# A change to a kernel

A Trainium2 kernel in raw Bass for eight cores. Each change is traced through the code before it is run; then its result is given, and at the end why.

## The inputs

From the reference program:

~~~python
D_MODEL = 1024
BATCH = 1
SEQ = 1024
DEPTH = 1
D_MIX = D_MODEL
CONV_WIDTH = D_MIX // 2
CONV_K = 3
ATTN_HEADS = 8
HEAD_DIM = 64
ATTN_WIDTH = ATTN_HEADS * HEAD_DIM
IDX_HEADS = 8
IDX_DIM = 64
TOPK_MAX = 256
Q_BLOCK = 128
GROUP_DIM = 64
N_GROUPS = D_MIX // GROUP_DIM
NORM_EPS = 1e-6
NEG_INF = -1e30
IN_SPLIT_SIZES = (CONV_WIDTH, CONV_WIDTH, CONV_WIDTH, CONV_WIDTH,
                  ATTN_WIDTH, ATTN_WIDTH, ATTN_WIDTH, ATTN_WIDTH,
                  IDX_HEADS * IDX_DIM, IDX_DIM, IDX_HEADS)
IN_COLS = sum(IN_SPLIT_SIZES)
kernel_name = "hybrid_shortconv_dsa_alibi_adaln"
_drawn_inputs = setup_inputs
def setup_inputs(seed: int = 0) -> dict:
    key = jax.random.key(seed)
    ks = jax.random.split(key, 12)
    f32 = jnp.float32
    x = jax.random.normal(ks[0], (BATCH, SEQ, D_MODEL), f32)
    c = jax.random.normal(ks[1], (BATCH, D_MODEL), f32)
    w_ada = jax.random.normal(ks[2], (DEPTH, D_MODEL, 3 * D_MODEL), f32) * (0.5 * D_MODEL ** -0.5)
    b_ada = jax.random.normal(ks[3], (DEPTH, 3 * D_MODEL), f32) * 0.02
    w_in = jax.random.normal(ks[4], (DEPTH, D_MODEL, IN_COLS), f32) * (D_MODEL ** -0.5)
    conv_w = jax.random.normal(ks[5], (DEPTH, CONV_K, CONV_WIDTH), f32) * (CONV_K ** -0.5)
    conv_b = jax.random.normal(ks[6], (DEPTH, CONV_WIDTH), f32) * 0.02
    idx_k_gain = 1.0 + 0.02 * jax.random.normal(ks[7], (DEPTH, IDX_DIM), f32)
    idx_k_bias = 0.02 * jax.random.normal(ks[8], (DEPTH, IDX_DIM), f32)
    mix_norm_gain = 1.0 + 0.02 * jax.random.normal(ks[9], (DEPTH, D_MIX), f32)
    w_out = jax.random.normal(ks[10], (DEPTH, D_MIX, D_MODEL), f32) * (D_MIX ** -0.5)
    final_gain = 1.0 + 0.02 * jax.random.normal(ks[11], (D_MODEL,), f32)
    return {"x": x, "c": c, "w_ada": w_ada, "b_ada": b_ada, "w_in": w_in,
            "conv_w": conv_w, "conv_b": conv_b, "idx_k_gain": idx_k_gain,
            "idx_k_bias": idx_k_bias, "mix_norm_gain": mix_norm_gain,
            "w_out": w_out, "final_gain": final_gain}
def setup_inputs(seed=0):
    import zlib
    import numpy as np
    out = dict(_drawn_inputs(seed))
    spreads = {}
    factors = {'conv_b': 8.0,
     'idx_k_gain': 4.777,
     'idx_k_bias': 5.523,
     'mix_norm_gain': 8.0,
     'final_gain': 2.824}
    for name, (base, spread) in spreads.items():
        noise = np.random.default_rng([zlib.crc32(name.encode()), seed]).standard_normal(out[name].shape)
        drawn = base * np.exp(spread * noise) if base else spread * noise
        out[name] = __import__('jax').numpy.asarray(drawn.astype(out[name].dtype))
    for name, factor in factors.items():
        out[name] = (out[name] * factor).astype(out[name].dtype)
    return out
~~~

## The kernel

This version passes the check below. Parts that the changes do not touch are left out, as marked.

~~~python
from contextlib import ExitStack
import concourse.bass as bass
from concourse import mybir
CORES = 8
P = 128
S = 1024
DM = 1024
KT = DM // P
NT = S // P
HALF = 512
HD = 64
HEADS = 8
# ... lines 13 to 25 left out
COL = {"cb": 0, "cc": 512, "cx": 1024, "cz": 1536, "q": 2048, "k": 2560, "v": 3072, "az": 3584, "qi": 4096}
# ... lines 27 to 37 left out
STREAM = (["k0", "k1"] + [f"qi{i}" for i in range(4)] + ["k3"]
          + [f"{n}{i}" for n in ("az", "cz", "cb", "q", "g") for i in range(4)]
          + [n for t in range(CT) for n in (f"cc{t}", f"cx{t}")]
          + [f"g{i}" for i in range(4, KT)] + [f"wo{i}" for i in (0, 1, 2, 3, 4, 7)])
APART = ["wo5", "wo6"]
PLACE = {n: i for i, n in enumerate(STREAM + APART)}
SPLIT = {n: i for i, n in enumerate([n for n in STREAM if n[0] not in "gw"] + [f"wo{i}" for i in range(KT)])}
USED = {n: i for i, n in enumerate(["k0", "k1"] + [f"qi{i}" for i in range(4)] + ["k2"] + list(SPLIT)[6:])}
TAKEN = {1: 0, 0: 1, 2: 2, 3: 3}
def build(nc, xt, xo, vecs, w_ki, w_ada, w_v, w_k2, stream, gate_bias, fgain_in, out):
    with ExitStack() as ctx:
# ... lines 49 to 52 left out
        def sem(name):
            return ctx.enter_context(nc.semaphore(name))
# ... lines 55 to 63 left out
        k_raw, k_sq, z_k, ki_s, qi2, qi_raw, _, over_first = region(
            ("k_raw", [P, S], F32), ("k_sq", [P, NT, HD], F32), ("z_k", [P, NT, HD], F32), ("ki_s", [P, S], F32R),
            ("qi2", [P, PAIRS, 2, 2, P], F32R), ("qi_raw", [P, S], F32), ("before_over", [P, S], F32),
            ("over_first", [P, S], BF16))
# ... lines 68 to 87 left out
        over, c_b = region(("over", [P, S], BF16), ("c_b", [P, HALF], F32))
        sb("region_r", [P, S], F32)
        score = sb("score", [P, S], F32)
        (silu_row,) = region(("silu_row", [P, S], F32))
# ... lines 92 to 132 left out
        ps_l = ps("ps_l", [P, 2, S])
# ... lines 134 to 157 left out
        mod_made = sem("mod_made")
# ... lines 159 to 229 left out
        y_high = sem("y_high")
        y_low = sem("y_low")
        out_mm = sem("out_mm")
        out_added = sem("out_added")
        fin_squared = sem("fin_squared")
        fin_base = sem("fin_base")
        fin_root = sem("fin_root")
        gain_done = sem("gain_done")
        out_done = sem("out_done")
# ... lines 239 to 244 stand in the diff
        own_made = sem("own_made")
        own_high = sem("own_high")
        own_low = sem("own_low")
        k_raw_made = sem("k_raw_made")
        k_scaled = sem("k_scaled")
        ki_bias_mm = sem("ki_bias_mm")
        ki_bias = sem("ki_bias")
        shift_high = sem("shift_high")
        shift_low = sem("shift_low")
# ... lines 254 to 279 left out
        def bank_of_k(c):
            return (in_halves(ps_l[:, 1, :]), ps_p[:], ps_m[:], in_halves(ps_l[:, 1, :]))[c]
        def bank_of_score(i):
            return in_halves(ps_l[:, 0, :]) if i % 2 else ps_p[:]
# ... lines 284 to 291 left out
        def bank_of_v(t):
            return ps_m[:, t, :] if t < 2 else ps_l[:, (t - 2) % 4 // 2, cols(t % 2)]
        def doubled(t):
            return t.rearrange("p (g c n) -> p g c n", c=2, n=HD)
        def ki_parts(a):
            return ps_l[:, 0, :].rearrange("p (t a n) -> p t a n", t=NT, a=2)[:, :, a, :]
# ... lines 298 to 305 left out
        def _(sp):
            sp.dma_start(vec[:], vecs).then_inc(vec_in, 16)
            def load_x(kt):
                sp.dma_start(x_in[:, kt, :], xt[:, kt, :]).then_inc(x_loaded[kt], 16)
            def load(name):
                i = PLACE[name]
                if i >= SLOTS:
                    before = STREAM[i - SLOTS]
                    if before in SPLIT:
                        sp.wait_ge(w_used, USED[before] + 1)
                    else:
                        sp.wait_ge(gate_added, int(before[1:]) + 1)
                sp.dma_start(ring_raw[:, i % SLOTS, :], stream[i]).then_inc(w_loaded[i % SLOTS], 16)
            def load_ada(a, kt):
                if a == 1:
                    sp.wait_ge(mod_made, kt + 1)
                sp.dma_start(ada[:, kt, :], w_ada[a, kt]).then_inc(ada_in[kt], 16)
# ... lines 323 to 335 stand in the diff
            for kt in range(KT):
                load_ada(1, kt)
            for i in range(4):
                load(f"qi{i}")
            load("k3")
            for i in range(4):
                sp.wait_ge(mod_made, KT + i + 1)
                sp.dma_start(wv_raw[:, 2 * i:2 * i + 2, :], w_v[:, 2 * i:2 * i + 2, :]).then_inc(v_in[i], 16)
            for name in STREAM[PLACE["k3"] + 1:]:
# ... lines 345 to 347 left out
                if name == "cx2":
# ... lines 349 to 357 left out
                load(name)
# ... lines 359 to 364 left out
        def _(pool):
# ... lines 366 to 384 left out
            def slab_low(name):
                pool.wait_ge(w_high, SPLIT[name] + 1)
                G.tensor_tensor(part(ring_lo, name), part(ring_raw, name), part(ring_hi, name).bitcast(F32),
                                ALU.subtract).then_inc(w_low, 1)
# ... lines 389 to 391 left out
            slab_low("k0")
            G.tensor_tensor(wi_cat[:, :, HEADS:], wki_raw[:, :, HD:KIW], wi_cat[:, :, 0:HEADS].bitcast(F32),
                            ALU.subtract).then_inc(ki_w_low, 1)
            for h in range(HEADS):
                G.memset(head_scale[:, h:h + 1], ATT_SCALE / SLOPE[h])
            for i in range(BITS):
                G.memset(bits[:, i:i + 1], 1 << (BITS - 1 - i))
            G.memset(bits[:, BITS:BITS + 1], 0)
            slab_low("k1")
            link(G.iota(score[:], pattern=[[1, S]], base=0, channel_multiplier=0, allow_small_or_imprecise_dtypes=True))
            pool.wait_ge(vec_in, 16)
# ... lines 403 to 409 stand in the diff
            for i in range(4):
                pool.wait_ge(wv_high, i + 1)
# ... lines 412 to 418 stand in the diff
            pool.wait_ge(v_mm, NT // 2)
# ... lines 420 to 425 stand in the diff
                if k > 0:
                    pool.wait_ge(gate_added, k)
                G.tensor_tensor(gate_part, gate_part, part(ring_raw, f"g{k}", k=2, n=HALF), ALU.add).then_inc(gate_added, 1)
            def conv_product(t):
                pool.wait_ge(conv_copied, t + 1)
                G.tensor_tensor(conv_in[:, t % 2, :, 0, :], conv_in[:, t % 2, :, 0, :], conv_in[:, t % 2, :, 1, :],
                                ALU.add).then_inc(conv_added, 1)
                pool.wait_ge(conv_added, t + 1)
                G.tensor_tensor(u[:, t * CW:(t + 1) * CW], conv_in[:, t % 2, 0, 0, :], conv_in[:, t % 2, 1, 0, :],
                                ALU.mult).then_inc(u_made, 1)
                pool.wait_ge(u_made, t + 1)
                before = u[:, t * CW:t * CW + HALO]
                G.tensor_scalar(before, before, own[:, 1:2], 0.0, ALU.mult, ALU.add).then_inc(u_clear, 1)
            def conv_taps(t):
                pool.wait_ge(u_clear, t + 1)
                pool.wait_ge(conv_first, t + 1)
                for j in range(2):
                    n = 2 * t + j
                    if n > 0:
                        pool.wait_ge(conv_tap, n)
                    tap = V_CW + j * CT + t
                    G.tensor_scalar(tap_out, u[:, t * CW + j:t * CW + j + P], vec[:, tap:tap + 1], 0.0, ALU.mult,
                                    ALU.add).then_inc(conv_scaled, 1)
# ... lines 449 to 463 stand in the diff
            for i in range(KT):
                slab_low(f"wo{i}")
        @block.scalar
        def _(act):
            A = nc.scalar
            act.wait_ge(vec_in, 16)
            A.activation(silu_c[:, 0, :], vec[:, V_C:V_C + KT], ACT.Tanh, scale=0.5).then_inc(silu_tanh, 1)
            def square(kt):
                act.wait_ge(x_loaded[kt], 16)
                if kt >= 4:
                    act.wait_ge(x_summed, kt - 3)
                A.activation(sq[:, sq_slot(kt), :], x_in[:, kt, :], ACT.Square).then_inc(x_sq, 1)
            def scaled_high(kt):
                act.wait_ge(mod_made, kt + 1)
                A.activation(h_hi[:, kt, :], x_in[:, kt, :], ACT.Copy, scale=mod[:, 0, kt:kt + 1]).then_inc(h_high, 1)
            def slab_high(name):
                act.wait_ge(*loaded(name))
                A.activation(part(ring_hi, name), part(ring_raw, name), ACT.Copy).then_inc(w_high, 1)
            act.wait_ge(const_step, 1)
            A.activation(tiny[:, 0:1], eps[:], ACT.Sqrt)
            square(0)
            act.wait_ge(silu_spread, 1)
            A.activation(in_halves(silu_row[:]), ps_m[:], ACT.Copy).then_inc(silu_saved, 1)
            scaled_high(0)
# ... lines 488 to 502 stand in the diff
            A.activation(root[:, 0, :], ps_m[:, 0, 0:NT], ACT.Sqrt, scale=1.0 / DM, bias=eps[:, 0:1]).then_inc(r_root, 1)
            act.wait_ge(r_spread, 1)
            A.activation(in_halves(r_all[:]), ps_m[:], ACT.Copy).then_inc(r_copied, 1)
            def keys_high(c):
                act.wait_ge(k_scaled, TAKEN[c] + 1)
                for e in range(2):
                    A.activation(key_view(c, e, True), bank_of_k(c)[rows_of(e), :, :], ACT.Copy).then_inc(k_high, 1)
            def own_shifted(kt):
                if kt == 0:
                    act.wait_ge(own_scaled, 1)
                act.wait_ge(mod_made, KT + kt + 1)
                A.activation(h_raw[:, kt, 0, :], h_raw[:, kt, 0, :], ACT.Identity, scale=mod[:, 0, kt:kt + 1],
                             bias=mod[:, 1, kt:kt + 1]).then_inc(own_made, 1)
            def turned_high(dst, src, turned, done):
                for half in range(2):
                    act.wait_ge(turned, half + 1)
                    A.activation(dst[:, 2 * half:2 * half + 2, :, 0, :], two_pairs(src, half), ACT.Copy).then_inc(done, 1)
            def values_weight_high(i):
                act.wait_ge(v_in[i], 16)
# ... lines 522 to 530 stand in the diff
            A.activation(h_own[:, :, 1, :], h_raw[:, :, 0, :], ACT.Copy).then_inc(own_high, 1)
# ... lines 532 to 539 stand in the diff
            slab_high("qi3")
            act.wait_ge(ki_var, 1)
            A.activation(root_k[:, 0, :], kvar[:], ACT.Sqrt, scale=1.0 / HD, bias=eps[:, 0:1]).then_inc(ki_root, 1)
            keys_high(0)
            slab_high("k3")
            values_weight_high(0)
            values_weight_high(1)
            act.wait_ge(ki_turned, 1)
            for half in range(2):
                A.activation(ki_s[0:HD, cols(half)], ps_l[0:HD, 0, cols(half)], ACT.Identity,
                             bias=vec[0:HD, V_KB:V_KB + 1]).then_inc(ki_high, 1)
            act.wait_ge(w_used, USED["qi3"] + 1)
            A.activation(doubled(qi_raw[:]), groups(ps_p[:, 0, :]).unsqueeze(2).to_broadcast([P, HEADS, 2, HD]),
                         ACT.Copy).then_inc(qi_copied, 1)
            values_weight_high(2)
            turned_high(qi2, ps_p, qi_turned, qi_high)
            for i in range(HEADS):
                act.wait_ge(scored, i + 1)
                A.activation(bank_of_score(i), bank_of_score(i), ACT.Relu).then_inc(relu_done, 1)
                if i == 1:
                    values_weight_high(3)
                if i == 3:
                    slab_high("az0")
                if i == 5:
                    slab_high("az1")
            keys_high(2)
            slab_high("az2")
            slab_high("az3")
            def value_high(t):
# ... lines 569 to 571 left out
                A.activation(v_s[:, t, :, 0:HD], groups(bank_of_v(t)), ACT.Copy, scale=root[:, 1, t:t + 1]).then_inc(v_high, 1)
            def gate_tanh(j, last):
                act.wait_ge(w_used, USED[last] + 1)
                A.activation(z_gate[:, j, :], ps_m[:, j, :], ACT.Tanh, scale=0.5).then_inc(z_tanh, 1)
            def gate_slab(k):
                act.wait_ge(*loaded(f"g{k}"))
                A.activation(part(ring_raw, f"g{k}"), part(ring_raw, f"g{k}"), ACT.Copy,
                             scale=silu_c[:, 2, k:k + 1]).then_inc(gate_scaled, 1)
            slab_high("cz0")
# ... lines 581 to 583 left out
            slab_high("cz1")
            slab_high("cz2")
            gate_tanh(0, "az3")
            slab_high("cz3")
            slab_high("cb0")
            value_high(2)
            slab_high("cb1")
            slab_high("cb2")
            gate_tanh(1, "cz3")
            slab_high("cb3")
            slab_high("q0")
            value_high(3)
            slab_high("q1")
            slab_high("q2")
            act.wait_ge(w_used, USED["cb3"] + 1)
# ... lines 599 to 608 stand in the diff
            slab_high("cc1")
            value_high(6)
            act.wait_ge(bv_summed, 1)
            A.activation(b_v2[0:2, :], ps_p[0:2, 0, :], ACT.Copy).then_inc(bv_taken, 1)
            slab_high("cx1")
            slab_high("cc2")
            value_high(7)
            turned_high(q2, ps_m, q_turned, q_high)
            act.wait_ge(bv_spread, 1)
            A.activation(b_v, ps_p[:, 1, :], ACT.Copy).then_inc(bv_copied, 1)
            def softmax_exp(h):
                act.wait_ge(masked, h + 1)
                A.activation(logit[:, h % 2, :], logit[:, h % 2, :], ACT.Exp, scale=-1.0, bias=neg_max[:, h:h + 1],
                             accum_out=w_sum[:, h:h + 1]).then_inc(exp_done, 1)
            def conv_copy(t):
                act.wait_ge(w_used, USED[f"cx{t}"] + 1)
                if t >= 2:
# ... lines 626 to 634 stand in the diff
                    act.wait_ge(p_turned, 2 * h + half + 1)
                    if h >= 2:
                        act.wait_ge(pv_done, h - 1)
                    A.activation(pt[:, h % 2, 0, cols(half)], ps_l[:, 1, cols(half)], ACT.Copy).then_inc(pt_high, 1)
            def mixed_high(n, first, last, bank):
                act.wait_ge(y_turned, n + 1)
                for kt in range(first, last):
                    A.activation(yt_hi[:, kt, :], bank[:, (kt - first) * P:(kt - first + 1) * P], ACT.Copy,
                                 scale=half_gain[:, kt:kt + 1]).then_inc(y_high, 1)
            def attention_root(pr):
                act.wait_ge(var_done, 2 * (pr + 1) + (1 if pr >= 2 else 0))
                for h in (2 * pr, 2 * pr + 1):
                    last = A.activation(rs[:, 0, 1, h:h + 1], var[:, 1, h:h + 1], ACT.Sqrt, scale=1.0 / HD,
                                        bias=tiny[:, h:h + 1])
                last.then_inc(rs_root, 1)
            def conv_started(t):
                act.wait_ge(u_made, t + 1)
                A.activation(conv_t[:, t * P:(t + 1) * P], u[:, t * CW + 2:t * CW + 2 + P], ACT.Identity,
                             scale=vec[:, V_CW + 2 * CT + t:V_CW + 2 * CT + t + 1],
                             bias=vec[:, V_CB + t:V_CB + t + 1]).then_inc(conv_first, 1)
            for h in range(HEADS):
                turned_p_high(h)
                if 1 <= h < HEADS - 1:
# ... lines 658 to 683 stand in the diff
            slab_high("wo7")
            attention_root(3)
            mixed_high(2, CT + 2, CT + 3, ps_l[:, 1, HALF:])
            mixed_high(3, CT + 3, KT, ps_m[:, 0, :])
            for h in range(2):
                act.wait_ge(out_added, h + 1)
                A.activation(fin_sq[:, h, :], result[:, h, :], ACT.Square, accum_out=fin[:, h:h + 1]).then_inc(fin_squared, 1)
            act.wait_ge(fin_base, 1)
            act.wait_ge(fin_squared, 2)
            A.activation(fin[:, 3:4], fin[:, 1:2], ACT.Sqrt, scale=1.0 / DM, bias=fin[:, 2:3]).then_inc(fin_root, 1)
        @block.vector
        def _(dve):
# ... lines 696 to 707 left out
            def modulate(a, kt, silu):
                dve.wait_ge(ada_in[kt], 16 * (a + 1))
                V.tensor_tensor_reduce(ada[:, kt, :], ada[:, kt, :], silu, 1.0,
                                       vec[:, (V_SCALE, V_SHIFT)[a] + kt:(V_SCALE, V_SHIFT)[a] + kt + 1],
                                       ALU.mult, ALU.add, mod[:, a, kt:kt + 1]).then_inc(mod_made, 1)
            def sum_square(kt):
                dve.wait_ge(x_sq, kt + 1)
                if kt > 1:
                    dve.wait_ge(x_summed, kt - 1)
                V.tensor_tensor(sq[:, 0, :], sq[:, 0, :], sq[:, sq_slot(kt), :], ALU.add).then_inc(x_summed, 1)
            def scaled_low(kt):
                dve.wait_ge(h_high, kt + 1)
                V.scalar_tensor_tensor(h_lo[:, kt, :], x_in[:, kt, :], mod[:, 0, kt:kt + 1], h_hi[:, kt, :].bitcast(F32),
                                       ALU.mult, ALU.subtract).then_inc(h_low, 1)
            silu_bank = ps_m[:].rearrange("p a n -> p (a n)")
            dve.wait_ge(silu_saved, 1)
            modulate(0, 0, silu_bank)
            scaled_low(0)
            dve.wait_ge(const_step, 7)
# ... lines 727 to 737 stand in the diff
            def keys_low(c):
                for e in range(2):
                    dve.wait_ge(k_high, 2 * TAKEN[c] + e + 1)
                    V.tensor_tensor(key_view(c, e, False), bank_of_k(c)[rows_of(e), :, :],
                                    key_view(c, e, True).bitcast(F32), ALU.subtract).then_inc(k_low, 1)
            def turned_low(dst, src, high, done):
                for half in range(2):
                    dve.wait_ge(high, half + 1)
# ... lines 746 to 772 stand in the diff
            dve.wait_ge(own_high, 1)
            V.tensor_tensor(h_own[:, :, 0, :], h_raw[:, :, 0, :], h_own[:, :, 1, :].bitcast(F32),
                            ALU.subtract).then_inc(own_low, 1)
            keys_scaled(0)
            dve.wait_ge(ki_sq, 1)
            V.tensor_reduce(kvar[:], k_sq[:], axis=mybir.AxisListType.X, op=ALU.add).then_inc(ki_var, 1)
            dve.wait_ge(ki_root, 1)
            link(V.reciprocal(root_k[:, 1, :], root_k[:, 0, :]))
            V.tensor_tensor(z_k[:], ki_parts(1), root_k[:, 1, :].unsqueeze(2).to_broadcast([P, NT, HD]),
                            ALU.mult).then_inc(ki_z, 1)
            keys_low(0)
# ... lines 784 to 787 left out
            for half in range(2):
                dve.wait_ge(ki_high, half + 1)
                V.scalar_tensor_tensor(ki_s[HD:P, cols(half)], ps_l[0:HD, 0, cols(half)], vec[0:HD, V_KB:V_KB + 1],
                                       ki_s[0:HD, cols(half)].bitcast(F32), ALU.add, ALU.subtract).then_inc(ki_low, 1)
            turned_low(qi2, ps_p, qi_high, qi_low)
            dve.wait_ge(wi_taken, 1)
            dve.wait_ge(const_done, 1)
            dve.wait_ge(qi_low, 2)
            for i in range(HEADS):
                dve.wait_ge(relu_done, i + 1)
                if i > 0:
# ... lines 799 to 804 stand in the diff
                V.scalar_tensor_tensor(v_s[:, t, :, HD:P], groups(bank_of_v(t)), root[:, 1, t:t + 1],
                                       v_s[:, t, :, 0:HD].bitcast(F32), ALU.mult, ALU.subtract).then_inc(v_low, 1)
            def gate_z(j):
                dve.wait_ge(z_tanh, j + 1)
                V.scalar_tensor_tensor(z_gate[:, j, :], z_gate[:, j, :], 1.0, ps_m[:, j, :], ALU.add,
                                       ALU.mult).then_inc(z_done, 1)
            def queries_scaled():
                dve.wait_ge(w_used, USED["q3"] + 1)
                for half in range(2):
                    four = slice(4 * half, 4 * half + 4)
                    V.tensor_tensor(doubled(q_raw[:, half, :]),
                                    groups(ps_p[:, 1, :])[:, four, :].unsqueeze(2).to_broadcast([P, 4, 2, HD]),
                                    head_scale[:, four].unsqueeze(2).unsqueeze(3).to_broadcast([P, 4, 2, HD]),
                                    ALU.mult).then_inc(q_scaled, 1)
            def gate_sum(k):
                dve.wait_ge(*loaded(f"g{k}"))
                dve.wait_ge(gate_added, k)
                V.scalar_tensor_tensor(gate_part, part(ring_raw, f"g{k}", k=2, n=HALF), silu_c[:, 2, k:k + 1], gate_part,
# ... lines 823 to 829 stand in the diff
                link(V.tensor_scalar(miss[:], cnt[:, 0:1], float(TOPK), lost, ALU.is_lt, ALU.mult))
                link(V.tensor_scalar(cand[:], cand[:], miss[:, 0:1], bits[:, i:i + 1], ALU.bitwise_xor, ALU.bitwise_xor))
# ... lines 832 to 840 stand in the diff
                    step(*of)
            dve.wait_ge(dist_made, 1)
            link(V.tensor_scalar(level[:], cand[:, 0:1].bitcast(F32), NEG / 2, None, ALU.max))
            link(V.tensor_scalar(rank, score2, level[:, 0:1], 0.0, ALU.is_gt, ALU.add, accum_out=cnt[:, 0:1]))
            link(V.tensor_scalar(cnt[:, 1:2], cnt[:, 0:1], -1.0, float(TOPK), ALU.mult, ALU.add))
            link(V.tensor_scalar(equal, score2, level[:, 0:1], None, ALU.is_equal))
            link(V.tensor_tensor_scan(rank[:, 0], equal[:, 0], equal[:, 0], 0.0, ALU.add, ALU.max))
            link(V.tensor_tensor_scan(rank[:, 1], equal[:, 1], equal[:, 1], rank[:, 0, HALF - 1:], ALU.add, ALU.max))
            value_low(6)
# ... lines 850 to 866 left out
            def mask(h):
# ... lines 868 to 870 left out
                V.tensor_tensor_reduce(logit[:, h % 2, :], ps_l[:, 0, :], score[:], -SLOPE[h], 3e38, ALU.add, ALU.min,
                                       neg_max[:, h:h + 1]).then_inc(masked, 1)
            def turned_p_low(h):
                for half in range(2):
                    dve.wait_ge(pt_high, 2 * h + half + 1)
                    V.tensor_tensor(pt[:, h % 2, 1, cols(half)], ps_l[:, 1, cols(half)],
# ... lines 877 to 902 left out
                    V.scalar_tensor_tensor(y_a[:, at], o_raw[:, at], rs[:, 1, 1, h:h + 1], z_gate[:, 0, at], ALU.mult,
                                           ALU.mult).then_inc(y_made, 1)
            def mixed_low(first, last, bank):
                dve.wait_ge(y_high, last)
                for kt in range(first, last):
                    V.scalar_tensor_tensor(yt_lo[:, kt, :], bank[:, (kt - first) * P:(kt - first + 1) * P],
                                           half_gain[:, kt:kt + 1], yt_hi[:, kt, :].bitcast(F32), ALU.mult,
                                           ALU.subtract).then_inc(y_low, 1)
            value_low(7)
# ... lines 912 to 932 stand in the diff
                    conv_norm()
            normalise(0)
            normalise(1)
            normalise(2)
            mixed_low(0, CT, ps_p[:, 0, :])
            sum_out(3)
            mixed_low(CT, CT + 2, ps_l[:, 1, 0:HALF])
            mixed_low(CT + 2, CT + 3, ps_l[:, 1, HALF:])
            normalise(3)
# ... lines 942 to 959 left out
        def _(pe):
# ... lines 961 to 973 left out
            def index_key(kt):
# ... lines 975 to 977 left out
                for half in range(2):
                    dst = ps_l[:, 0, cols(half)]
# ... lines 980 to 992 left out
            for kt in range(KT):
# ... lines 994 to 999 left out
                    pe.wait_ge(r_inverse, 1)
                    for t in range(NT):
                        last = T.matmul(ps_m[:, t // 4, t % 4 * P:(t % 4 + 1) * P],
                                        root[:, 1, t:t + 1].to_broadcast([P, P]), ident[:], start=True, stop=True)
                    last.then_inc(r_spread, 1)
                if kt == 1:
                    first_keys(1, 0)
                if kt >= 1:
                    first_keys(1, kt)
# ... lines 1009 to 1014 stand in the diff
            def keys_half(c, half, first=0, last=KT):
                for kt in range(first, last):
                    ins = keys(c, kt, half)
                if half == 1 and last == KT:
                    ins.then_inc(w_used, 1)
            def project_slab(group, i, dst):
                name = f"{group}{i}"
                pe.wait_ge(w_low, SPLIT[name] + 1)
                hi, lo = (part(r, name, k=2, n=HALF) for r in (ring_hi, ring_lo))
# ... lines 1024 to 1029 left out
            def project(group, dst):
                for i in range(4):
                    project_slab(group, i, dst)
# ... lines 1033 to 1044 left out
            pe.wait_ge(mod_made, 2 * KT)
            pe.wait_ge(k_raw_made, 1)
            for kt in range(KT):
                last = T.matmul(ps_l[0:HD, 0, 0:1], wki_raw[:, kt, 0:HD], mod[:, 1, kt:kt + 1], start=(kt == 0),
# ... lines 1049 to 1052 left out
            for t in range(NT):
                last = T.matmul(ps_l[:, 0, t * P:(t + 1) * P], k_raw[:, t * P:(t + 1) * P],
# ... lines 1055 to 1062 left out
            for t in range(NT):
                last = T.transpose(ps_l[0:HD, 0, t * P:(t + 1) * P], z_k[:, t, :], ident[:])
# ... lines 1065 to 1111 left out
            project("az", ps_m[:, 0, :])
            value_passes(2)
            pe.wait_ge(v_low, 2)
            project("cz", ps_m[:, 1, :])
            value_passes(3)
            pe.wait_ge(rel_added, HEADS)
            project("cb", ps_p[:, 0, :])
# ... lines 1119 to 1135 left out
            def logits(h):
# ... lines 1137 to 1142 left out
                for half in range(2):
                    dst = ps_l[:, 0, cols(half)]
# ... lines 1145 to 1147 left out
            def conv_slab(t, a):
                name = (f"cc{t}", f"cx{t}")[a]
                if t == 0:
                    pe.wait_ge(bv_copied, 1)
                else:
                    pe.wait_ge(conv_copied, t)
                pe.wait_ge(w_low, SPLIT[name] + 1)
                hi, lo = (part(r, name, k=KT, n=P) for r in (ring_hi, ring_lo))
                dst = ps_p[:, a, 0:2 * CW]
                for kt in range(KT):
                    T.matmul(dst, hi[:, kt, :], h_own[:, kt].rearrange("p a n -> p (a n)"), start=(kt == 0), stop=False)
# ... lines 1159 to 1166 stand in the diff
                for half in range(2):
                    if h >= 1:
                        pe.wait_ge(pt_low, 2 * h - 1 + half)
                    turn(ps_l[:, 1, cols(half)], logit[:, h % 2, cols(half)]).then_inc(p_turned, 1)
            def weigh(h):
                pr, e = h // 2, h % 2
                if e == 0:
                    if pr == 0:
                        pe.wait_ge(q_low, 2)
# ... lines 1176 to 1190 left out
                    dst = ps_p[:, half, :]
                    T.matmul(dst, yt_hi[:, kt, :], hi[:, half, :], start=(kt == 0), stop=False)
                    T.matmul(dst, yt_hi[:, kt, :], lo[:, half, :], start=False, stop=False)
                    last = T.matmul(dst, yt_lo[:, kt, :], hi[:, half, :], start=False, stop=(kt == KT - 1))
                    if kt == KT - 1:
                        last.then_inc(out_mm, 1)
                if kt < KT - 1 and halves[-1] == 1:
                    last.then_inc(w_used, 1)
            for h in range(HEADS):
# ... lines 1200 to 1218 stand in the diff
                if h == 7:
                    pe.wait_ge(y_made, 1)
                    turn(ps_p[:, 0, :], y_c).then_inc(y_turned, 1)
            weigh(HEADS - 1)
            pe.wait_ge(y_made, 1 + 4)
            turn(ps_l[:, 1, 0:HALF], y_a, 2).then_inc(y_turned, 1)
            project_out(0)
            project_out(1)
            pe.wait_ge(y_made, 1 + 6)
            turn(ps_l[:, 1, HALF:], y_a[:, 2 * P:], 1).then_inc(y_turned, 1)
# ... lines 1229 to 1237 left out
def kernel(x, c, w_ada, b_ada, w_in, conv_w, conv_b, idx_k_gain, idx_k_bias, mix_norm_gain, w_out, final_gain):
# ... lines 1239 to 1248 left out
    for name in STREAM + APART:
        group, i = name.rstrip("0123456789"), int(name[-1])
        if group == "wo":
            slab = wo[i * P:(i + 1) * P]
        elif group == "g":
            slab = wa[:, i, 2 * DM:3 * DM]
        elif group in ("k", "cc", "cx"):
            slab = w[:, :, COL[group] + i * P:COL[group] + (i + 1) * P]
        else:
            slab = w[:, 2 * i:2 * i + 2, COL[group]:COL[group] + HALF]
# ... lines 1259 to 1289 left out
~~~

## The check

Each version is built for the chip and then run in the instruction-level simulator with its race detector on. The run must end, and the outputs must be finite and agree with the reference within bounds. A version can fail by a data race, a semaphore race, a deadlock, NaN or inf, wrong values, a read of memory that it has not written, or a refusal by the build. The simulator fills memory that was never written with NaN and refuses most reads of bytes that still belong to an earlier tile. The race detector takes semaphore waits and drains, with what follows from them, as order. Queue order serves between TensorE's matmuls and transposes, except in the row-tile case below; on another engine it does not order a compute instruction's write after an earlier compute instruction's read, whatever the distance. It also counts as data races, when nothing orders them, two engines on one PSUM bank and 32-partition quadrant, reads included; two matmuls from different row tiles of one tiling mode into one bank and quadrant; and two Pool instructions in which different Q7 cores both read or both write the same 16 partitions, the cores being counted from each operand's start partition. A wait on an engine's compute instruction covers its earlier compute instructions. Most reads of SBUF or PSUM bytes last written under another tensor's name are refused, padding included.

## Change 1, to the kernel above

~~~diff
--- before.py
+++ after.py
@@ -239,6 +239,7 @@
         silu_saved = sem("silu_saved")
         own_scaled = sem("own_scaled")
         k2_high = sem("k2_high")
+        silu_moved = sem("silu_moved")
         k2_low = sem("k2_low")
         apart_in = [sem("apart_in0"), sem("apart_in1")]
         u_clear = sem("u_clear")
@@ -323,13 +324,11 @@
             load_x(0)
             load_ada(0, 0)
             sp.dma_start(wki_raw[:].rearrange("p k n -> p (k n)"), w_ki).then_inc(ki_in, 16)
+            load("k0")
             load_x(1)
             load_ada(0, 1)
-            load("k0")
-            load_x(2)
-            load_ada(0, 2)
             load("k1")
-            for kt in range(3, KT):
+            for kt in range(2, KT):
                 load_x(kt)
                 load_ada(0, kt)
             sp.dma_start(k2_raw[:], w_k2).then_inc(k2_in, 16)
@@ -403,7 +402,7 @@
             link(G.tensor_scalar(score[:], score[:], own[:, 0:1], NEG, ALU.is_lt, ALU.mult))
             G.affine_select(out=score[:, OWN:S], in_=score[:, OWN:S], compare_op=ALU.is_ge, fill=NEG, base=0,
                             pattern=[[-1, P]], channel_multiplier=1).then_inc(const_done, 1)
-            pool.wait_ge(mod_made, 2 * KT)
+            pool.wait_ge(mod_made, KT + 4)
             for i in range(4):
                 slab_low(f"qi{i}")
             slab_low("k3")
@@ -412,7 +411,7 @@
                 two = slice(2 * i, 2 * i + 2)
                 G.tensor_tensor(wv_lo[:, two, :], wv_raw[:, two, :], wv_hi[:, two, :].bitcast(F32),
                                 ALU.subtract).then_inc(wv_low, 1)
-            for group in ("az", "cz", "cb", "q"):
+            for group in ("az", "cz", "cb"):
                 for i in range(4):
                     slab_low(f"{group}{i}")
             pool.wait_ge(w_used, USED["k3"] + 1)
@@ -420,6 +419,8 @@
             G.memset(gate_part, 0.0).then_inc(gate_cleared, 1)
             G.iota(neg_dist, pattern=[[HALF, 2], [1, HALF]], base=-OWN, channel_multiplier=-1,
                    allow_small_or_imprecise_dtypes=True).then_inc(dist_made, 1)
+            for i in range(4):
+                slab_low(f"q{i}")
             pool.wait_ge(bias_in, 16)
             for k in range(KT // 2):
                 pool.wait_ge(gate_scaled, k + 1)
@@ -449,15 +450,17 @@
                     pool.wait_ge(conv_scaled, n + 1)
                     dst = conv_t[:, t * P:(t + 1) * P]
                     G.tensor_tensor(dst, dst, tap_out, ALU.add).then_inc(conv_tap, 1)
+            for name in ("cc0", "cx0", "cc1", "cx1"):
+                slab_low(name)
             pool.wait_ge(selected, 1)
-            for name in ("cc0", "cx0", "cc1", "cx1", "cc2", "cx2"):
-                slab_low(name)
             conv_product(0)
+            slab_low("cc2")
+            conv_product(1)
+            slab_low("cx2")
+            conv_taps(0)
             slab_low("cc3")
-            conv_taps(0)
-            conv_product(1)
+            conv_taps(1)
             slab_low("cx3")
-            conv_taps(1)
             for t in range(2, CT):
                 conv_product(t)
                 conv_taps(t)
@@ -488,15 +491,16 @@
             act.wait_ge(ki_in, 16)
             A.activation(wki_cat[:, :, 0:HD], wki_raw[:, :, 0:HD], ACT.Copy).then_inc(ki_w_high, 1)
             A.activation(wi_cat[:, :, 0:HEADS], wki_raw[:, :, HD:KIW], ACT.Copy).then_inc(ki_w_high, 1)
+            slab_high("k0")
             square(1)
             scaled_high(1)
-            slab_high("k0")
-            square(2)
-            scaled_high(2)
             slab_high("k1")
-            for kt in range(3, KT):
+            for kt in range(2, KT):
                 square(kt)
-                scaled_high(kt)
+                if kt < 6:
+                    scaled_high(kt)
+            scaled_high(6)
+            scaled_high(7)
             act.wait_ge(k2_in, 16)
             A.activation(k2_hi[:], k2_raw[:], ACT.Copy).then_inc(k2_high, 1)
             act.wait_ge(x_mm, 1)
@@ -522,9 +526,16 @@
                 act.wait_ge(mod_made, KT + 4 + i + 1)
                 two = slice(2 * i, 2 * i + 2)
                 A.activation(wv_hi[:, two, :], wv_raw[:, two, :], ACT.Copy).then_inc(wv_high, 1)
-            for kt in range(6):
+            for kt in range(3):
                 own_shifted(kt)
+            act.wait_ge(k_raw_made, 1)
+            A.activation(ps_l[:, 0, :], silu_row[:], ACT.Copy).then_inc(silu_moved, 1)
+            own_shifted(3)
+            slab_high("qi0")
             keys_high(1)
+            slab_high("qi1")
+            own_shifted(4)
+            own_shifted(5)
             own_shifted(6)
             own_shifted(7)
             act.wait_ge(own_made, KT)
@@ -532,8 +543,6 @@
             A.activation(shift2[:, :, 0], mod[:, 1, :], ACT.Copy).then_inc(shift_high, 1)
             act.wait_ge(ki_bias, 1)
             A.activation(k_raw[0:HD, :], k_raw[0:HD, :], ACT.Identity, bias=b_ki[0:HD, 0:1]).then_inc(ki_copied, 1)
-            slab_high("qi0")
-            slab_high("qi1")
             slab_high("qi2")
             act.wait_ge(ki_tok, 1)
             A.activation(k_sq[:], ki_parts(0), ACT.Square).then_inc(ki_sq, 1)
@@ -599,10 +608,8 @@
             A.activation(c_b[:], ps_p[:, 0, :], ACT.Copy).then_inc(cb_copied, 1)
             slab_high("q3")
             value_high(4)
-            gate_slab(0)
-            gate_slab(1)
-            gate_slab(2)
-            gate_slab(3)
+            for k in range(KT // 2):
+                gate_slab(k)
             slab_high("cc0")
             value_high(5)
             slab_high("cx0")
@@ -626,9 +633,10 @@
                     act.wait_ge(u_made, t - 1)
                 src = ps_p[:, :, 0:2 * CW]
                 A.activation(conv_in[:, t % 2].rearrange("p a c n -> p a (c n)"), src, ACT.Copy).then_inc(conv_copied, 1)
-            softmax_exp(0)
             conv_copy(0)
             slab_high("cx2")
+            softmax_exp(0)
+            conv_copy(1)
             softmax_exp(1)
             def turned_p_high(h):
                 for half in range(2):
@@ -658,26 +666,26 @@
                     softmax_exp(h + 1)
                 if h == 0:
                     slab_high("cc3")
-                if h == 1:
                     slab_high("cx3")
-                if h < 3:
-                    conv_copy(h + 1)
+                if h < 2:
+                    conv_copy(h + 2)
                 if h < CT:
                     conv_started(h)
-                if h == 4:
+                if h == 3:
                     slab_high("wo0")
                     slab_high("wo1")
-                if h == 5:
+                if h == 4:
                     slab_high("wo2")
                     slab_high("wo3")
+                if h == 5:
+                    slab_high("wo4")
+                    slab_high("wo5")
                 if h == 6:
                     act.wait_ge(var_done, 1 + 4)
                     A.activation(rs[:, 0, 0, :], var[:, 0, :], ACT.Sqrt, scale=1.0 / HD, bias=eps[:, 0:1]).then_inc(rs_root, 1)
                     attention_root(0)
                     attention_root(1)
-            slab_high("wo4")
-            slab_high("wo5")
-            slab_high("wo6")
+                    slab_high("wo6")
             attention_root(2)
             mixed_high(0, 0, CT, ps_p[:, 0, :])
             mixed_high(1, CT, CT + 2, ps_l[:, 1, 0:HALF])
@@ -727,11 +735,14 @@
             V.tensor_scalar(centre_gain[:], centre_gain[:], vec[:, V_KG:V_KG + 1], None, ALU.mult).then_inc(centre_scaled, 1)
             for kt in range(1, KT):
                 modulate(0, kt, silu_bank if kt < 6 else silu_row[:])
-                sum_square(kt)
+                if kt < KT - 1:
+                    sum_square(kt)
                 scaled_low(kt)
-                if kt == 1:
+                if kt == 3:
                     dve.wait_ge(centre_turned, 1)
                     V.tensor_scalar(centre[:, 1, :], ps_p[:, 1, 0:HD], 1.0, None, ALU.mult).then_inc(centre_done, 1)
+                if kt == KT - 2:
+                    sum_square(KT - 1)
             def keys_scaled(c):
                 dve.wait_ge(w_used, USED[f"k{c}"] + 1)
                 V.tensor_tensor(bank_of_k(c), bank_of_k(c), in_halves(r_all[:]), ALU.mult).then_inc(k_scaled, 1)
@@ -746,27 +757,26 @@
                     two = slice(2 * half, 2 * half + 2)
                     V.tensor_tensor(dst[:, two, :, 1, :], two_pairs(src, half), dst[:, two, :, 0, :].bitcast(F32),
                                     ALU.subtract).then_inc(done, 1)
-            def shift(kt):
-                modulate(1, kt, silu_row[:])
+            def shift(kt, silu=silu_row[:]):
+                modulate(1, kt, silu)
             shift(0)
             shift(1)
             dve.wait_ge(r_root, 1)
             V.reciprocal(root[:, 1, :], root[:, 0, :]).then_inc(r_inverse, 1)
-            shift(2)
-            shift(3)
             dve.wait_ge(k2_high, 1)
             V.tensor_tensor(k2_lo[:], k2_raw[:], k2_hi[:].bitcast(F32), ALU.subtract).then_inc(k2_low, 1)
-            shift(4)
+            shift(2)
             dve.wait_ge(r_copied, 1)
             V.tensor_tensor(h_raw[:, :, 0, :], x_in[:, :, OWN - HALO:S],
                             r_all[:, OWN - HALO:S].unsqueeze(1).to_broadcast([P, KT, CW]), ALU.mult).then_inc(own_scaled, 1)
-            shift(5)
-            keys_scaled(1)
-            shift(6)
             dve.wait_ge(ki_mm, 1)
             dve.wait_ge(own_scaled, 1)
             V.tensor_tensor(k_raw[:], ps_l[:, 0, :], r_all[:], ALU.mult).then_inc(k_raw_made, 1)
-            shift(7)
+            shift(3)
+            keys_scaled(1)
+            dve.wait_ge(silu_moved, 1)
+            for kt in range(4, KT):
+                shift(kt, ps_l[:, 0, :])
             keys_low(1)
             dve.wait_ge(ki_bias_mm, 1)
             V.tensor_scalar(b_ki[0:HD, :], ps_l[0:HD, 0, 0:1], 1.0, None, ALU.mult).then_inc(ki_bias, 1)
@@ -799,6 +809,8 @@
                     dve.wait_ge(rel_added, i)
                 V.scalar_tensor_tensor(in_halves(score[:]), bank_of_score(i), w_idx[:, i:i + 1], in_halves(score[:]),
                                        ALU.mult, ALU.add).then_inc(rel_added, 1)
+                if i == 5:
+                    keys_scaled(2)
             dve.wait_ge(rel_added, HEADS)
             def value_low(t):
                 dve.wait_ge(v_high, t + 1)
@@ -823,7 +835,7 @@
                                        ALU.mult, ALU.add).then_inc(gate_added, 1)
             link(V.memset(cand[:], 0))
             def bisect(i):
-                junk = over_first if i <= 3 else over
+                junk = over_first if i <= 2 else over
                 link(V.tensor_scalar(junk[:], score[:], cand[:, 0:1].bitcast(F32), 0.0, ALU.is_ge, ALU.add,
                                      accum_out=cnt[:, 0:1]))
                 lost = -1.0 if i == 0 else float(1 << (BITS - i))
@@ -832,9 +844,9 @@
             def shift_parted():
                 dve.wait_ge(shift_high, 1)
                 V.tensor_tensor(shift2[:, :, 1], mod[:, 1, :], shift2[:, :, 0].bitcast(F32), ALU.subtract).then_inc(shift_low, 1)
-            between = {0: [(keys_scaled, 2)], 1: [(keys_low, 2)], 2: [(keys_scaled, 3)], 3: [(keys_low, 3)], 4: [(value_low, 0)],
-                       5: [(value_low, 1)], 7: [(shift_parted,)], 9: [(gate_z, 0)], 11: [(value_low, 2)], 13: [(gate_z, 1)],
-                       16: [(value_low, 3)], 22: [(value_low, 4)], 24: [(queries_scaled,)], 27: [(value_low, 5)]}
+            between = {0: [(keys_low, 2)], 1: [(keys_scaled, 3)], 2: [(keys_low, 3)], 3: [(value_low, 0)], 5: [(value_low, 1)],
+                       7: [(shift_parted,)], 8: [(gate_z, 0)], 10: [(value_low, 2)], 13: [(gate_z, 1)], 15: [(value_low, 3)],
+                       21: [(value_low, 4)], 23: [(queries_scaled,)], 26: [(value_low, 5)]}
             for i in range(BITS + 1):
                 bisect(i)
                 for step, *of in between.get(i, []):
@@ -912,21 +924,22 @@
             turned_low(q2, ps_m, q_high, q_low)
             mask(0)
             mask(1)
+            gate_sum(4)
             for h in range(HEADS):
                 turned_p_low(h)
                 if h + 2 < HEADS:
                     mask(h + 2)
-                if h in (1, 2):
-                    gate_sum(h + 3)
-                if h == 3:
+                if h == 0:
+                    gate_sum(5)
+                if h == 1:
                     gate_sum(6)
                     gate_sum(7)
                 if h in (2, 4):
                     sum_out(h // 2 - 1)
-                if h == 4:
+                if h == 3:
                     dve.wait_ge(gate_spread, 1)
                     V.tensor_scalar(gate_all, ps_p[:], 1.0, None, ALU.mult).then_inc(gate_copied, 1)
-                if h == 5:
+                if h == 4:
                     conv_gate()
                 if h == 6:
                     sum_out(2)
@@ -1009,6 +1022,7 @@
                 if kt == 6:
                     pe.wait_ge(x_summed, KT - 1)
                     pe.wait_ge(mod_made, 6)
+                    pe.wait_ge(silu_saved, 1)
                     for t in range(NT):
                         last = T.matmul(ps_m[:, 0, t:t + 1], sq[:, 0, t * P:(t + 1) * P], ones[:, 0:1], start=True, stop=True)
                     last.then_inc(x_mm, 1)
@@ -1159,8 +1173,10 @@
                     last = T.matmul(dst[:, 0:CW], lo[:, kt, :], h_own[:, kt, 1, :], start=False, stop=(kt == KT - 1))
                 last.then_inc(w_used, 1)
             conv_slab(0, 0)
+            conv_slab(0, 1)
+            conv_slab(1, 0)
             logits(0)
-            conv_slab(0, 1)
+            conv_slab(1, 1)
             logits(1)
             def turn_p(h):
                 pe.wait_ge(exp_done, h + 1)
@@ -1200,19 +1216,19 @@
                 turn_p(h)
                 if h + 2 < HEADS:
                     logits(h + 2)
-                if h < 3:
-                    conv_slab(h + 1, 0)
-                    conv_slab(h + 1, 1)
+                if h < 2:
+                    conv_slab(h + 2, 0)
+                    conv_slab(h + 2, 1)
                 if h >= 1:
                     weigh(h - 1)
-                if h == 4:
+                if h == 2:
                     pe.wait_ge(conv_copied, CT)
                     pe.wait_ge(gate_added, KT)
                     for half in range(2):
                         last = T.matmul(ps_p[:, half, :], ones[:, 0:1].to_broadcast([P, P]), gate_part[:, half, :],
                                         start=True, stop=True)
                     last.then_inc(gate_spread, 1)
-                if h == 5:
+                if h == 4:
                     pe.wait_ge(gate_copied, 1)
                     pe.wait_ge(conv_tap, 2 * CT)
                     turn(ps_p[:, 1, :], conv_t).then_inc(conv_turned, 1)
~~~

### Trace

1. The diff, hunk by hunk.
 - New semaphore `silu_moved`.
 - SP: `k0` and `k1` load earlier among `x_in`/`ada`.
 - Pool: the wait before `slab_low("qi0")` drops from `mod_made` 16 to 12. The `q` slabs move behind `neg_dist`. `cc0`..`cx1` come before `selected`, and the conv products, slabs and taps are reordered.
 - ACT: the `k0`/`k1` slabs and `scaled_high(6)`, `(7)` move. `silu_row` is copied to `ps_l[:, 0, :]`, and the `qi0`/`qi1` slabs move. The gate slabs become a loop. `conv_copy(0)`, `(1)` come earlier, then `conv_copy(h + 2)`; the `cx3` and `wo` slabs move.
 - DVE: `sum_square(7)` comes one trip earlier, the centre copy goes to kt 3, shifts 4..7 read `ps_l[:, 0, :]`, and `keys_scaled(2)` enters the score loop. `over` is used from bisection 3, `between` moves, and gate sums and the `gate_all` copy move.
 - PE: a `silu_saved` wait is added, conv slabs are issued earlier, and gate spread and the conv turn come at earlier heads.

2. Is the copy into `ps_l[:, 0, :]` safe? ACT waits `k_raw_made` 1, which follows DVE's read of that tile (`V.tensor_tensor(k_raw[:], ps_l[:, 0, :], ...)`), itself after `ki_mm`. DVE waits `silu_moved` before shifts 4..7. The printed PE write that follows, `ps_l[0:HD, 0, 0:1]`, waits `mod_made` 2*KT = 16 and so follows all four reads. The bytes are written by ACT under `ps_l` before they are read. The Trainium skill's PSUM page allows ScalarE 4-byte writes and one PSUM tensor input per VectorE instruction; `ada` is the SBUF one. This closes.

3. Can the engines reach that copy? DVE does shifts 0..2, so `mod_made` is 11, which serves `own_shifted(0..2)`. `k_raw_made` follows without waiting for ACT beyond `r_copied`, issued earlier. Shift 3 gives 12, which serves `own_shifted(3)`, and `keys_scaled(1)` gives `k_scaled` 1 for `keys_high(1)`. ACT has already passed `silu_moved` by then. Shifts 4..7 serve `own_shifted(4..7)`. No cycle.

4. Does `sum_square(7)` a trip early break the squares? ACT's `square(7)` waits `x_summed` 4 and precedes `scaled_high(6)`, so DVE at kt 6 finds `x_sq` 8 reachable. The PE sum waits `x_summed` 7 and `mod_made` 6, which covers DVE's reads of `ps_m`, and `silu_saved` covers ACT's. This closes.

5. Do slab counters keep their meaning? ACT's slab order is k0, k1, qi0..qi3, k3, az, cz, cb, q, cc0, cx0, cc1, cx1, cc2, cx2, cc3, cx3, wo0..wo7, which is `SPLIT` order. Pool's order of `slab_low` is the same. PE uses conv slabs (0,0), (0,1), (1,0), (1,1), (2,0)..(3,1), matching `USED`. The counts are consistent.

6. `keys_scaled(2)` inside the score loop waits `w_used` 7 with `rel_added` already heading to 6. The PE lines that place `k2` are left out. Its tile is `ps_m`, whereas the scores use `ps_p` and `ps_l[:, 0, :]`, and nothing printed makes it depend on a later score. For `over`, `keys_low(3)` still precedes the first use: formerly step 3 then bisection 4, now step 2 then bisection 3.

7. Does the conv chain start? PE issues conv_slab(0,0), (0,1), so `cx0` is used. ACT's `conv_copy(0)` brings `conv_copied` to 1, and PE issues (1,0), `logits(0)`, (1,1). Pool put `cc0`..`cx1` low parts out before `selected`, so `w_low` is satisfied. ACT does `slab_high("cx2")`, `softmax_exp(0)`, `conv_copy(1)`; `conv_copied` is 2. Pool runs product 0, `cc2`, product 1, `cx2`. First trips proceed.

8. Head 0. PE does `turn_p(0)`, `logits(2)`, conv_slab(2,0), (2,1); `w_low` through `cx2` is available before Pool's `conv_taps(0)`. ACT does `turned_p_high(0)`, the `cc3` and `cx3` high slabs, `conv_copy(2)` (needs `cx2` used and `u_made` 1, both reachable), then `conv_started(0)`, giving `conv_first` 1. Pool's `conv_taps(0)` waits `conv_first` 1 and goes on to `slab_low("cc3")`. This head closes.

9. Head 1. Does Pool's new order still feed PE? Pool after `slab_low("cc3")` has `conv_taps(1)` and only then `slab_low("cx3")`. In `conv_taps(1)`, `pool.wait_ge(conv_first, t + 1)` asks for 2. The only printed increment of `conv_first` is in `conv_started`, once per t, so the second is `conv_started(1)`.
 - ACT at h = 1 runs `turned_p_high(1)`, `softmax_exp(2)`, then, since `h < 2`, `conv_copy(3)`, and only after that `conv_started(1)`.
 - `conv_copy(3)` begins with `act.wait_ge(w_used, USED["cx3"] + 1)`.
 - That count comes from PE's conv_slab(3,1), whose `pe.wait_ge(w_low, SPLIT[name] + 1)` for `cx3` needs the low part of `cx3`.
 - Pool has completed low slabs only through `cc3`, so `w_low` stands at `SPLIT["cx3"]`, one short.
 The cycle is: Pool waits for ACT's `conv_started(1)`, ACT waits for PE's `cx3`, PE waits for Pool's `slab_low("cx3")`.

10. Could something loosen the cycle? All waits stand on in-order engine queues, and each instruction behind one is held. `w_low` counts one per slab in `SPLIT` order, and `w_used` for `cx3` is the last of the conv counts; later `w_used` increments come from `project_out`, behind the blocked PE. In the earlier code `slab_low("cx3")` stood before `conv_taps(1)`, and ACT's `conv_copy(2)` at h = 1 did not need `cx3`. Both sides moved, so the cycle is new.

11. Do the remaining places fail earlier? Gate sums: `gate_sum(4)` follows Pool's four sums, and `gate_added` 8 for the PE spread at head 2 depends on DVE at h = 1, with no printed race. The `gate_all` copy and `conv_gate` at heads 3 and 4 lie behind the stop. Conv buffers: `conv_copy(2)` waits `u_made` 1 before reusing slot 0, so no overlap comes first.

12. Weighing: the silu copy and the moved slabs close on printed waits. The three-engine cycle at conv tile 1/3 depends on no timing and is met on every schedule. The forecast is that Pool, ScalarE and TensorE stop at head 1 and the run never ends.

Verdict before the run: it deadlocks (chance of passing: 3 in 100).

### Result

The version deadlocked.

~~~text
DeadlockException: Deadlock detected!
simulate(): machine quiescent with 39 timeline(s) still parked — deadlock:
  core 0 I-1239: parked on SemWait { wait: SyncWait { sync_type: semaphore, id: 208, ant_name: Some("pt_high"), wait_mode: sem_ge_imm, wait_value: Some(5), wait_reg: None }, receive_overhead_ns: 7 }
  core 0 I-174: parked on SemWait { wait: SyncWait { sync_type: semaphore, id: 151, ant_name: Some("w_used"), wait_mode: sem_ge_imm, wait_value: Some(32), wait_reg: None }, receive_overhead_ns: 0 }
  core 0 I-2309: parked on SemWait { wait: SyncWait { sync_type: semaphore, id: 150, ant_name: Some("w_low"), wait_mode: sem_ge_imm, wait_value: Some(31), wait_reg: None }, receive_overhead_ns: 29 }
[cut]
~~~

## Trying a fix

Step 9 found it: ScalarE's `conv_copy(3)` asks for `w_used` 32, TensorE's `conv_slab(3, 1)` is the `w_low` 31 line, and `pt_high` 5 is VectorE's `turned_p_low(2)`, starved behind them. The `cx3` low part must precede Pool's `conv_first` 2 wait.

~~~diff
--- before.py
+++ after.py
@@ -460,6 +460,6 @@
             conv_taps(0)
             slab_low("cc3")
+            slab_low("cx3")
             conv_taps(1)
-            slab_low("cx3")
             for t in range(2, CT):
                 conv_product(t)
~~~

ScalarE issues the `cx3` high part at head 0, before `conv_copy(3)`, so Pool can bring `w_low` to 31. TensorE then brings `w_used` to 32 and `conv_started(1)` frees the taps. Taps 2 and 3 need only ScalarE heads 2 and 3, and slab order stays that of `SPLIT`. The risk is a race that the stop hid: the earlier `wo` slabs or `gate_all` copy may reuse bytes under left-out waits. Chance of passing: 77 in 100.

The patched version passed the check.

The run bears out the swap as a cure, in the simulator only, as the patched version was not run on a chip. It gives up `conv_taps(1)` ahead of the `cx3` split. The `w_used` 32 line need not be ScalarE's: SP's `sp.wait_ge(w_used, USED[before] + 1)` can ask 32 too. Pool's `conv_first` 2 wait is not among the lines that the message shows before its cut; that side of the loop is read from the code. `conv_started` before `conv_copy` would also break the loop, untested.

## Why change 1 failed

The rule that decides the case is that each queue runs its waits in order, so an instruction ready behind a blocked wait stays held. The Trainium skill's hang page names unsatisfiable semaphore waits as a cause. Before the change Pool issued `slab_low("cx3")` ahead of `conv_taps(1)`, and ScalarE's head 1 ran `conv_copy(2)`. No timing enters, so a chip would likewise wait until the execution timeout; not run.

The trace in hindsight. Step 9 decided it, and it holds. Step 6 leans on left-out lines for where TensorE fills the `k2` bank. The patched version settles, for the simulator, the doubts of steps 2, 3, 4, 6 and 11: the copy of `silu_row` into `ps_l`, the early `sum_square(7)`, `keys_scaled(2)` in the score loop and the moved gate sums all stand there unchanged. The run reported no second fault, and none of the races that the forecast feared.

To carry over. When a change reorders a software pipeline on several in-order queues, list for each moved wait what its producer must pass first on its own queue, at each head, and look for a loop; here a slab split placed behind taps that needed ScalarE's later step.
